# A change to a kernel

A Trainium2 kernel in raw Bass. Each change is traced through the code before it is run; then its result is given, and at the end why.

## The inputs

From the reference program:

~~~python
D_MODEL = 1024
BATCH = 1
SEQ = 512
DEPTH = 2
HEAD_DIM = 64
MLA_HEADS = 6
MLA_NOPE = 64
MLA_ROPE = 32
MLA_V = 64
MLA_Q_LORA = 256
MLA_KV_LORA = 128
NSA_HEADS = 6
NSA_KV_HEADS = 2
NSA_GROUP = NSA_HEADS // NSA_KV_HEADS
NSA_BRANCHES = 3
CMP_LEN = 32
CMP_STRIDE = 16
CMP_HIDDEN = 128
SEL_LEN = 64
SEL_TOPK = 16
WINDOW = 512
SB_HEADS = 4
D_MIX = MLA_HEADS * MLA_V + NSA_HEADS * HEAD_DIM + SB_HEADS * HEAD_DIM
D_FF = 2816
ROPE_THETA = 500000.0
PARTIAL_ROT = HEAD_DIM // 4
Q_BLOCK = 128
EPS = 1e-6
NEG_INF = -1e30
FORCE_SCORE = 1e4
NSA_KV_W = NSA_KV_HEADS * HEAD_DIM
IN_WIDTHS = (MLA_Q_LORA, MLA_KV_LORA, MLA_ROPE,
             NSA_HEADS * HEAD_DIM,
             NSA_KV_W, NSA_KV_W, NSA_KV_W, NSA_KV_W, NSA_KV_W, NSA_KV_W,
             NSA_HEADS * NSA_BRANCHES,
             SB_HEADS * HEAD_DIM, SB_HEADS * HEAD_DIM, SB_HEADS * HEAD_DIM)
D_IN = sum(IN_WIDTHS)
DEPTH_2 = 1
CHUNK = 128
GM_GROUPS = 8
GM_GROUP_DIM = 64
WINDOW_2 = 128
Q_HEADS = 8
def setup_inputs(seed=0):
    out = dict(first_inputs(seed))
    for name, value in second_inputs(seed + 1).items():
        if name != "x":
            out[name + "_2"] = value
    return out
def setup_inputs(seed=0):
    import zlib
    import numpy as np
    out = dict(_drawn_inputs(seed))
    spreads = {}
    factors = {'mla_q_norm': 5.514,
     'mla_kv_norm': 4.479,
     'nsa_gate_bias': 4.326,
     'nsa_cmp_pos_k': 8.0,
     'ffn2_norm': 2.926,
     'attn_norm_g_2': 3.288,
     'gm_v_norm_g_2': 6.896,
     'gm_b_spatial_2': 6.128,
     'attn_sinks_2': 61.112,
     'ffn_norm_g_2': 2.679,
     'router_group_b_2': 3.308,
     'router_expert_b_2': 32.913}
    for name, (base, spread) in spreads.items():
        noise = np.random.default_rng([zlib.crc32(name.encode()), seed]).standard_normal(out[name].shape)
        drawn = base * np.exp(spread * noise) if base else spread * noise
        out[name] = __import__('jax').numpy.asarray(drawn.astype(out[name].dtype))
    for name, factor in factors.items():
        out[name] = (out[name] * factor).astype(out[name].dtype)
    return out
~~~

## The kernel

This version passes the check below. Parts that the changes do not touch are left out, as marked.

~~~python
from contextlib import ExitStack
import numpy as np
import concourse.bass as bass
from concourse import mybir
ALU = mybir.AluOpType
ACT = mybir.ActivationFunctionType
AX = mybir.AxisListType
F32 = mybir.dt.float32
F32R = mybir.dt.float32r
P = 128
S = 512
D = 1024
KC = D // P
# ... lines 14 to 18 left out
FS = 256
# ... lines 20 to 25 left out
for _name, _n in (("ident", 128), ("ones", 128), ("negones", 128), ("negtri", 128), ("causal", 128),
                  ("strict", 128), ("tril", 128), ("r_mla", 96), ("r_nsa", 128), ("cos_mla", 512),
                  ("sin_mla", 512), ("cos_nsa", 512), ("sin_nsa", 512), ("cmp_mask", 4 * 31),
                  ("cmp_valid", 4), ("desc4", 4), ("desc16", 16), ("group_rows", 4 * 128),
                  ("bucket_rows", 384), ("window_row", 384), ("tok_ids", 16), ("iota", 128)):
# ... lines 31 to 102 left out
HEADS = [("mla", h) for h in range(6)] + [("nsa", h) for h in range(6)]
SB_HEADS = 4
T_LIN = len(MIX)
OUT_SEQ = [("p", 0), ("p", 1), ("p", 2), ("p", 3), ("sb", 0), ("p", 4), ("sb", 1), ("p", 5), ("p", 6), ("sb", 2),
           ("sb", 3), ("p", 7)] + [("q", c) for c in range(KC)]
OUT_T = {j: T_LIN + len(HEADS) + i for i, j in enumerate(OUT_SEQ)}
# ... lines 109 to 116 left out
LAST_TICKET = {}
for _i, _j in enumerate(MIX):
    if _j[2] is not None:
        LAST_TICKET[_j[2]] = _i
MIX_DMAS = [1, 3, 4, 3, 1, 2, 1, 1, 1, 1, 2, 2, 1, 1, 1, 1, 1, 1, 1]
W_OUT0 = 14
NLM = len(MIX_DMAS)
COMPRESS_AFTER = {("sk", 1): (1, 0, 8), ("rope", 8): (1, 8, 16), ("sv", 1): (0, 0, 8), ("rope", 11): (0, 8, 16)}
GELU_IN_AT = {("rope", 9): 1, ("rope", 0): 0}
GELU_AT = {("sv", 1): 1, ("uq", 2): 0}
# ... lines 127 to 135 stand in the diff
SB_PLACE = {0: (0, 0), 1: (1, P), 2: (2, 0), 3: (1, 0)}
UNITS = []
for _kind, _h in HEADS:
    for _i in range(TB):
# ... lines 140 to 144 left out
SWA_UNITS = [(h, i) for h in range(8) for i in range(TB)]
NX = 16
XF = 512
# ... lines 148 to 156 left out
def build(nc, a, out):
    with ExitStack() as ctx:
        def sb(name, shape):
            return ctx.enter_context(nc.sbuf_tensor(name, shape, F32))
        def sem(name):
            return ctx.enter_context(nc.semaphore(name))
        const = sb("const", [P, _CN])
        def cst(name, rows=P, lo=0, hi=None):
            c0, c1 = _CONST[name]
            return const[0:rows, c0 + lo:(c1 if hi is None else c0 + hi)]
# ... lines 167 to 173 left out
        slot = [sb(f"weights{s}", [P, 2048]) for s in range(3)]
# ... lines 175 to 177 left out
        et = sb("exp_tile", [P, 2, S])
        rt = sb("recip_tile", [P, S])
# ... lines 180 to 210 left out
        rank = sb("rank", [P, 2, TB])
# ... lines 212 to 217 left out
        eps_sq = sb("eps_sq", [P, 1])
# ... lines 219 to 259 left out
        ws_T = et[:, :, :].rearrange("p a (b c) -> p (a b) c", c=P)
# ... lines 261 to 310 left out
        out_hi = [split_at(f"out_hi{j}", [P, 1536], "arena", 3072 + 1536 * j) for j in range(2)]
        out_lo = [split_at(f"out_lo{q}", [P, 1536], "weights", 2048 * q) for q in range(3)]
        LOAD_COLS = [KC * w for w in (256, 224, 256, 256, 256, 256, 128, 256, 256, 256)]
        acc = [ctx.enter_context(nc.psum_tensor(f"acc{i}", [P, S], F32)) for i in range(2)]
        score = [ctx.enter_context(nc.psum_tensor(f"score{i}", [P, S], F32)) for i in range(4)]
        turn = [ctx.enter_context(nc.psum_tensor(f"turn{i}", [P, S], F32)) for i in range(2)]
# ... lines 317 to 328 left out
        w_loaded = [sem(f"w_loaded{s}") for s in range(3)]
        small_loaded = sem("small_loaded")
        acc_full = sem("acc_full")
        acc_free = [sem(f"acc_free{i}") for i in range(2)]
# ... lines 333 to 336 left out
        rstd_ready = sem("rstd_ready")
        h_ready = sem("h_ready")
# ... lines 339 to 444 left out
        def full_at(l, base, n):
            return at(l, TLF, base + n + 1)
# ... lines 447 to 459 left out
        w_in, w_out = dmajor("w_in"), dmajor("w_out")
# ... lines 461 to 463 left out
        x_in = arena[:, 0:4096].rearrange("p (b d) -> p b d", d=D)
# ... lines 465 to 470 left out
        def s3(s, c, n):
            return slot[s][:, 0:c * n].rearrange("p (c n) -> p c n", n=n)
        SECOND = ([("u", 0), ("u", 256), ("v", 0), ("v", 256), ("q", 0), ("q", 256), ("kv", 0)]
                  + [("gate", c) for c in range(0, 2048, 256)]
                  + [("pa", 0), ("pa", 512), ("pb", 0), ("pb", 512)]
# ... lines 476 to 484 stand in the diff
                 + [("gate", c, 7 + c // 2) for c in range(6, 16)]
                 + [("pa", c, 15 + c // 4) for c in range(8)]
                 + [("pb", c, 17 + c // 4) for c in range(8)]
                 + [("wo", c, 19 + c // 2) for c in range(8)]
                 + [("route", 0, None), ("routet", 0, None), ("rank", 0, None)])
        NT2 = len(SEC_T)
        assert NSEC % 3 == 2
        T2 = {(n, i): j for j, (n, i, _) in enumerate(SEC_T)}
        LAST2 = {ld: j for j, (_, _, ld) in enumerate(SEC_T) if ld is not None}
        SV_STEP = 12
        block = ctx.enter_context(nc.Block())
        @block.sync
        def _(sp):
            sp.dma_start(x_in, x_tok).then_inc(x_loaded, 16)
            sp.dma_start(const[:, :], a["const"]).then_inc(x_loaded, 16)
            with nc.allow_non_contiguous_dma(reason="small parameter vectors, once"):
                for i, name in enumerate(("ffn1_norm", "mix_norm", "ffn2_norm")):
# ... lines 502 to 530 left out
            def ffn(l, ph):
                def load(s, sl, ap):
                    if not isinstance(sl, int) or sl > 0 or ph == 0:
                        sp.wait_ge(w_split[s], slices_at(l, ph, sl))
                    else:
                        sp.wait_ge(acc_full, mix_full(l, W_DONE[s]))
                    sp.dma_start(s3(s, KC, FS) if s < 2 else s3(2, 2, D), ap).then_inc(w_loaded[s], 16)
# ... lines 538 to 543 left out
            def mix_loads(l):
                wi = w_in[l]
                def cols(s, c0, n, at_=0, w=256):
                    sp.dma_start(s3(s, KC, w)[:, :, at_:at_ + n], wi[:, :, c0:c0 + n]).then_inc(w_loaded[s], 16)
                for n in range(NLM):
# ... lines 549 to 551 left out
                    else:
                        if n - 3 < N_SPLIT:
                            sp.wait_ge(mix_w_split, at(l, N_SPLIT, n - 2))
                        else:
                            sp.wait_ge(acc_full, mix_full(l, LAST_TICKET[n - 3] + 1))
# ... lines 557 to 577 left out
                    elif n == 4:
                        cols(s, C_VC, 256)
                    elif n == 5:
                        cols(s, C_VS, 128)
                        cols(s, C_VW, 128, at_=128)
                    elif n == 6:
                        cols(s, C_KW, 128, w=128)
                    elif n == 7:
                        cols(s, C_SQ, 256)
                    elif n == 8:
                        cols(s, C_SK, 256)
                    elif n == 9:
                        cols(s, C_SV, 256)
                    elif n == 12:
                        sp.dma_start(s3(s, 2, 576), w_uq[l]).then_inc(w_loaded[s], 16)
                    elif n == 13:
                        sp.dma_start(s3(s, 1, 768), w_ukv[l]).then_inc(w_loaded[s], 16)
                    elif n < 12:
# ... lines 596 to 604 stand in the diff
                ffn(l, 0)
                mix_loads(l)
                ffn(l, 1)
            L = DEPTH
# ... lines 609 to 611 left out
            for n, (name, c0) in enumerate(SECOND):
# ... lines 613 to 615 left out
                else:
                    sp.wait_ge(acc_full, full_at(L, 0, LAST2[n - 3] + 1))
                if name == "q":
                    for c in range(2):
                        for g in range(2):
                            h = c0 // 128 + c + 4 * g
                            sp.dma_start(s3(s, KC, 256)[:, :, 128 * c + 64 * g:128 * c + 64 * g + 64],
                                         w_in2[:, :, 1024 + HD * h:1024 + HD * h + HD]).then_inc(w_loaded[s], 16)
                elif name in ("pa", "pb"):
                    sp.dma_start(s3(s, 4, 512), (w_pa if name == "pa" else w_pb)[:, :, c0:c0 + 512]
                                 ).then_inc(w_loaded[s], 16)
                elif name == "wo":
                    sp.dma_start(s3(s, KC, 256), w_out2[:, :, c0:c0 + 256]).then_inc(w_loaded[s], 16)
                else:
                    first = {"u": 0, "v": 512, "kv": 1536, "gate": 1792}[name]
                    sp.dma_start(s3(s, KC, 256), w_in2[:, :, first + c0:first + c0 + 256]
                                 ).then_inc(w_loaded[s], 16)
            sp.wait_ge(acc_full, full_at(L, 0, T2["wo", KC - 1] + 1))
# ... lines 634 to 677 left out
        L = DEPTH
# ... lines 679 to 700 left out
        def taken(eng, l, base, n):
            eng.wait_ge(acc_free[n % 2], free_at(l, base, n + 2))
# ... lines 703 to 723 left out
        def swa_info(n):
            h, i = SWA_UNITS[n]
            g, c = h // 4, h % 4
            lo = max(0, i - 1)
# ... lines 728 to 734 left out
        NSW = len(SWA_UNITS)
        U2 = DEPTH * NU
        @block.tensor
        def _(pe):
            mm = nc.tensor.matmul
            def acc_wait(l, base, n):
                pe.wait_ge(acc_free[n % 2], free_at(l, base, n))
                return acc[n % 2]
            def slot_wait(s, l, n_dmas):
                pe.wait_ge(w_loaded[s], at(l, 16 * SLOT_DMAS[s], 16 * n_dmas))
            def norm(k):
# ... lines 746 to 748 left out
                mm(turn[0][:, :], cst("ones"), h_T[:, KC - 1, :], start=False, stop=True).then_inc(ssq_full, 1)
            def slices(l, ph):
                base, gub = (B1, B2)[ph], ph * 2 * NSL
                def half(sl, w):
# ... lines 753 to 758 left out
                    hi, lo = [t[:, :].rearrange("p (c n) -> p c n", n=FS) for t in (w_hi[w], w_lo[w])]
                    def chunk(c, kc):
                        cols = slice(c * P, (c + 1) * P)
# ... lines 762 to 779 left out
                def down(sl, par, last):
# ... lines 781 to 783 left out
                    hi, lo = [t[:, :].rearrange("p (c n) -> p c n", n=D) for t in (w_hi[tile], w_lo[tile])]
                    for c in range(KC):
                        pe.wait_ge(acc_free[c % 2], at(l, TL // 2, base // 2 + sl * (KC // 2) + c // 2 + 1))
                        cols = slice(c * P, (c + 1) * P)
# ... lines 788 to 792 left out
                        m.then_inc(acc_full, 1)
                run_slices(pe, NSL, up, down)
            def linear(ps, s, width, col, m_cols, rhs, n_k, ready=None, chunk_ready=h_ready):
                for kc in range(n_k):
                    if ready is not None:
                        pe.wait_ge(chunk_ready, ready + kc + 1)
# ... lines 799 to 806 left out
            def linear_split(ps, n, width, col, m_cols, ready=None):
                for kc in range(KC):
                    if ready is not None:
                        pe.wait_ge(h_split, ready + kc + 1)
# ... lines 811 to 864 left out
            def mix(l):
# ... lines 866 to 879 left out
                for n, (name, i, ld, who) in enumerate(MIX):
# ... lines 881 to 885 left out
                    if (name, i) == ("kc", 0):
# ... lines 887 to 889 left out
                        mm(turn[1][:, :], cst("ones"), probs[:, 2, :], start=True, stop=True).then_inc(lssq_full, 1)
# ... lines 891 to 946 left out
                    m.then_inc(acc_full, 1)
# ... lines 948 to 961 left out
                def suffixes(h):
                    pe.wait_ge(sp_ready, at(l, SB_HEADS, h + 1))
                    for j in range(TB):
# ... lines 965 to 968 left out
                        for jj in range(j + 1, TB):
                            m = mm(ps[:, o + (jj - j) * P:o + S - j * P], cst("negones"),
# ... lines 971 to 973 left out
                def sb_values(h):
                    r = slice((h % 2) * HD, (h % 2) * HD + HD)
                    ps = acc_wait(l, BM, OUT_T["sb", h])
# ... lines 977 to 980 left out
                    m.then_inc(acc_full, 1)
                def out_first(c):
                    j = c // 2
                    if c == 0:
                        pe.wait_ge(o_split, at(l, 6, 6))
                    if c % 2 == 0:
                        pe.wait_ge(out_split, at(l, 4, j + 1))
# ... lines 988 to 1000 stand in the diff
                remaining(1)
                out_first(0)
                out_first(1)
# ... lines 1004 to 1013 left out
                out_first(5)
                suffixes(3)
                out_first(6)
# ... lines 1017 to 1023 stand in the diff
                for c in range(KC):
                    out_second(c)
            pe.sem_inc(acc_free[0], 1)
            pe.sem_inc(acc_free[1], 1)
            pe.sem_inc(acc_full, 1)
# ... lines 1029 to 1036 left out
            for c in range(KC):
                if c >= 2:
                    pe.wait_ge(x_final, c - 1)
                for b in range(TB):
                    m = nc.tensor.transpose(turn[c % 2][:, b * P:(b + 1) * P], x_in[:, b, c * P:(c + 1) * P], ident)
# ... lines 1042 to 1061 left out
            mm(turn[1][:, :], cst("ones"), o_T[:, 4, :], start=False, stop=True).then_inc(ssq_full, 2)
# ... lines 1063 to 1076 left out
            def chunk_of(ps, ld, width, col, hi, lo, kcs, n_k, ready=None, sem_=h_split):
                for kc in kcs:
                    if ready is not None:
                        pe.wait_ge(sem_, ready + kc + 1)
# ... lines 1081 to 1083 left out
            def tokens_of(ps, ld, col, n, blocks):
                for j, b in enumerate(blocks):
                    cols = slice(b * P, (b + 1) * P)
# ... lines 1087 to 1092 left out
            def linear2(n, name, i, ld, kcs=range(KC), ready=None):
                ps = acc_wait(L, 0, n) if kcs[0] == 0 else acc[n % 2]
                pe.wait_ge(sec_split, ld + 1)
                m = chunk_of(ps[:, :], ld, 256, (i % 2) * P, normed(mix_h[0]), normed(mix_h[1]), kcs, KC, ready)
                if kcs[-1] == KC - 1:
                    m.then_inc(acc_full, 1)
            def spatial(i):
# ... lines 1100 to 1110 left out
                m.then_inc(acc_full, 1)
            def sliding_and_gates():
# ... lines 1113 to 1118 left out
                def turns(n):
# ... lines 1120 to 1123 left out
                    for j in range(len(u["v"])):
                        m = nc.tensor.transpose(turn[n % 2][:, j * P:(j + 1) * P],
                                                probs[:, n % 3, j * P:(j + 1) * P], ident)
                    m.then_inc(t_full, 1)
                def values(n):
# ... lines 1129 to 1132 left out
                    pe.wait_ge(pt_ready, u0 + n + 1)
                    for j, v in enumerate(u["v"]):
                        m = mm(score[2 + t % 2][u["out"], u["blk"]], v, probs_T[:, n % 2, j * P:(j + 1) * P],
                               start=j == 0, stop=j == len(u["v"]) - 1, skip_group_check=True)
# ... lines 1137 to 1144 stand in the diff
                        scores(n + 3)
                    turns(n)
# ... lines 1147 to 1154 stand in the diff
            for n, (name, i, ld) in enumerate(SEC_T):
                if name == "sv":
                    continue
                if name == "gate":
                    if i == 0:
# ... lines 1160 to 1166 stand in the diff
                if name == "route":
                    norm(3 * L + 2)
                if name == "routet":
                    turn_h(0, 2)
                    pe.wait_ge(logit_ready, 1)
                if name == "rank":
# ... lines 1173 to 1181 left out
                elif name == "wst":
                    for g in range(4):
                        m = nc.tensor.transpose(ps[:, g * P:(g + 1) * P], ws_n[:, 4 * i + g, :], ident)
                elif name in ("pa", "pb"):
# ... lines 1186 to 1193 left out
                elif name == "route":
                    for kc in range(KC):
                        pe.wait_ge(h_ready, KC * (3 * L + 2) + kc + 1)
# ... lines 1197 to 1209 left out
                m.then_inc(acc_full, 1)
# ... lines 1211 to 1220 left out
            def gate_or_up(t, bank, n, q):
                for j in range(2):
                    pe.wait_ge(x_lo_ready[t], n * 2 + j + 1)
                    hi, lo = (w[t][j][:, :].rearrange("p (c f) -> p c f", f=XF) for w in (x_hi, x_lo))
# ... lines 1225 to 1235 left out
            def down_x(n, extra=None):
                pe.wait_ge(xhid_split, n + 1)
                pe.wait_ge(yslot_ready, n + 1)
                for j in range(2):
# ... lines 1240 to 1244 left out
                    hi, lo = (w[t][j][:, :].rearrange("p (c d) -> p c d", d=D) for w in (x_hi, x_lo))
                    for c in range(2):
                        for hf in range(2):
                            cols = slice(hf * S, (hf + 1) * S)
# ... lines 1249 to 1296 left out
        def _(act):
            fn = nc.scalar.activation
            def split_weights(l, ph, w, sl, tile=None):
                tile = w if tile is None else tile
                dmas = ph * (NSL + sum(MIX_DMAS[w::3]))
                act.wait_ge(w_loaded[w], at(l, 16 * SLOT_DMAS[w], 16 * dmas + sl * 16 + 16))
                fn(w_hi[tile][:, :], slot[w][:, :], ACT.Copy).then_inc(w_hi_ready[w], 1)
            def split_mix(l, n):
                dmas = NSL + sum(MIX_DMAS[n % 3:n + 1:3])
                act.wait_ge(w_loaded[n % 3], at(l, 16 * SLOT_DMAS[n % 3], 16 * dmas))
                if n >= 2:
                    act.wait_ge(acc_full, mix_full(l, LAST_TICKET[n - 2] + 1))
                w = LOAD_COLS[n]
                fn(mix_w[n % 2][0][:, 0:w], slot[n % 3][:, 0:w], ACT.Copy).then_inc(mix_w_hi_ready, 1)
            def split_second(n):
                s = n % 3
                act.wait_ge(w_loaded[s], 16 * (L * SLOT_DMAS[s] + sum(SEC_DMAS[s:n + 1:3])))
                if n >= 2:
                    act.wait_ge(acc_full, full_at(L, 0, LAST2[n - 2] + 1))
                fn(sec_hi[n % 2][:, :], slot[s][:, :], ACT.Copy).then_inc(sec_hi_ready, 1)
            def norm_both():
                k = 3 * L
                for c in range(KC):
                    act.wait_ge(x_final, k * KC + c + 1)
                    fn(h_T[:, c, :], x_T[:, c, :], ACT.Square)
                    act.drain()
                    fn(o_T[:, c, :], h_T[:, c, :], ACT.Copy, scale=g_both[:, 0, c:c + 1]
                       ).then_inc(squared, 1 if c < KC - 1 else KC + 1)
# ... lines 1325 to 1334 stand in the diff
                split_second(1)
            def norm(k, split=None, mix=None):
                for c in range(KC):
                    act.wait_ge(x_final, k * KC + c + 1)
# ... lines 1339 to 1344 left out
                fn(rstd[:, :], turn[0][:, :], ACT.Ln, scale=1.0 / D, bias=eps[:, :])
                act.drain()
                fn(rstd[:, :], rstd[:, :], ACT.Exp, scale=-0.5).then_inc(rstd_ready, 1)
                if split:
                    for c in range(KC):
                        act.wait_ge(h_ready, k * KC + c + 1)
                        fn(h_hi[:, c, :], h_T[:, c, :], ACT.Copy).then_inc(h_hi_ready, 1)
                if mix is not None:
                    for c in range(KC):
                        act.wait_ge(h_ready, k * KC + c + 1)
                        fn(mix_h[0][:, c, :], h_T[:, c, :], ACT.Copy).then_inc(h_hi_ready, 1)
                    split_mix(mix, 1)
            def slices(l, ph):
                gub, fb = ph * 2 * NSL, (F1, F2)[ph]
                def step(sl):
# ... lines 1360 to 1364 left out
                    if later:
                        if not isinstance(sl, int) or sl >= 2:
                            act.wait_ge(acc_full, full_at(l, fb, (sl - 1) * KC))
# ... lines 1368 to 1370 left out
                    for c in range(2):
                        fn(et[:, c, :], score[c][:, :], ACT.Exp, scale=-1.0).then_inc(sig_ready, 1)
# ... lines 1373 to 1377 left out
            def attend(l, per, u0, n_units, info, fr, fbase, head0, dest, sink):
                def exps(n):
# ... lines 1380 to 1387 left out
                    if sink:
                        m = fn(stats[:, 3, st:st + 1], sinks[:, u["h"]:u["h"] + 1], ACT.Exp,
                               bias=stats[:, 0, st:st + 1])
                    m.then_inc(exp_ready, 1)
                def evac_turn(n):
# ... lines 1393 to 1397 left out
                    fn(probs_T[0:r, n % 2, 0:w], turn[n % 2][0:r, 0:w], ACT.Copy).then_inc(pt_ready, 1)
                def head_out(n):
                    u = info(n)
                    if u["end"]:
                        t, c = head0 + u["head"], u["head"] // 2
                        act.wait_ge(pv_done, at(l, per, u0 + n + 1))
                        fn(dest[u["out"], c, :], acc[t % 2][u["out"], :], ACT.Copy
                           ).then_inc(acc_free[t % 2], 1)
# ... lines 1406 to 1417 left out
            def mix(l):
                for n, (name, i, ld, who) in enumerate(MIX):
                    if who == "act":
                        act.wait_ge(acc_full, mix_full(l, n + 1))
# ... lines 1422 to 1426 left out
                        else:
                            t, sc = EVAC[name, i]
                            m = fn(t, acc[n % 2][0:t.shape[0], 0:t.shape[1]], ACT.Copy, scale=sc)
                        m.then_inc(acc_free[n % 2], 1)
                    if ld is not None and ld + 2 < N_SPLIT and LAST_TICKET[ld] == n:
                        split_mix(l, ld + 2)
                    if (name, i) in GELU_AT:
                        act.wait_ge(gelu_pre, at(l, 2, 2 - GELU_AT[name, i]))
                        fn(cmp_t[:, 2, :], cmp_t[:, 1, :], ACT.Tanh, scale=GC).then_inc(gelu_exp, 1)
# ... lines 1436 to 1438 left out
                    if (name, i) == ("ks", 0):
                        act.wait_ge(lssq_full, l + 1)
                        fn(et[:, 0, :], turn[0][:, :], ACT.Ln, scale=1.0 / 256, bias=eps[:, :])
                        fn(et[:, 1, :], turn[1][:, :], ACT.Ln, scale=1.0 / 128, bias=eps[:, :])
                        act.drain()
                        fn(et[:, :, :], et[:, :, :], ACT.Exp, scale=-0.5).then_inc(lrstd_ready, 1)
                    if name == "gate":
                        taken(act, l, BM, n)
# ... lines 1447 to 1453 stand in the diff
                    fn(out_hi[j % 2][:, :], slot[ld % 3][:, 0:1536], ACT.Copy).then_inc(out_hi_ready, 1)
                def logs(h):
                    act.drain()
                    act.wait_ge(z_full, at(l, SB_HEADS, h + 1))
# ... lines 1458 to 1463 left out
                    fn(e, e, ACT.Exp, scale=-1.0)
                    act.drain()
                    fn(e, e, ACT.Ln, bias=1.0).then_inc(log_ready, 1)
                def shares(h):
                    act.wait_ge(suffix_full, at(l, SB_HEADS, h + 1))
                    if h >= 2:
                        act.wait_ge(acc_full, mix_full(l, OUT_T["sb", h - 2] + 1))
                    for b, n in SB_BANKS:
                        m = fn(sb_a[h % 2][:, b, 0:n], sb_bank[h % 2][b][:, 0:n], ACT.Exp)
                    m.then_inc(a_exp, 1)
                def sb_out(h):
                    t = OUT_T["sb", h]
                    act.wait_ge(acc_full, mix_full(l, t + 1))
                    r = slice((h % 2) * HD, (h % 2) * HD + HD)
                    fn(o_T[r, 6 + h // 2, :], acc[t % 2][r, :], ACT.Copy).then_inc(acc_free[t % 2], 1)
# ... lines 1479 to 1504 left out
            def gelu_tanh(j):
                act.wait_ge(gelu_pre, 2 * L + j + 1)
                fn(gelu_t[j % 2][:, :], gelu_t[j % 2][:, :], ACT.Tanh, scale=2 * GC).then_inc(gelu_exp, 1)
            def sliding_and_gates():
                u0 = L * NU
                def exps(n):
# ... lines 1511 to 1515 left out
                    fn(stats[:, 3, st:st + 1], sinks[:, u["h"]:u["h"] + 1], ACT.Exp,
                       bias=stats[:, 0, st:st + 1]).then_inc(exp_ready, 1)
                def evac_turn(n):
# ... lines 1519 to 1522 left out
                    fn(probs_T[:, n % 2, 0:w], turn[n % 2][:, 0:w], ACT.Copy).then_inc(pt_ready, 1)
# ... lines 1524 to 1530 left out
                def gate_out(g):
                    n = T2["gate", g]
                    act.wait_ge(acc_full, full_at(L, 0, n + 1))
# ... lines 1534 to 1536 left out
                    fn((sig_a if g < 8 else sig_b)[:, g % 8, :], acc[n % 2][:, :], ACT.Tanh, scale=0.5
                       ).then_inc(acc_free[n % 2], 1)
# ... lines 1539 to 1560 left out
            for n, (name, i, ld) in enumerate(SEC_T):
                if (name, i) == ("gate", 0):
                    sliding_and_gates()
                if name in ("u", "v", "q", "k", "vtok"):
                    act.wait_ge(acc_full, full_at(L, 0, n + 1))
# ... lines 1566 to 1578 left out
                    m.then_inc(acc_free[n % 2], 1)
# ... lines 1580 to 1583 left out
                if name == "k":
# ... lines 1585 to 1587 left out
                    fn(lnst[:, 3, :], lnst[:, 2, :], ACT.Exp, scale=-0.5).then_inc(ln_rstd, 1)
# ... lines 1589 to 1591 left out
                if name == "route":
                    norm(3 * L + 2)
                    act.wait_ge(acc_full, full_at(L, 0, n + 1))
                    fn(logit_T, acc[n % 2][0:20, :], ACT.Copy).then_inc(acc_free[n % 2], 1)
# ... lines 1596 to 1604 left out
            def split_x(t, n):
                for j in range(2):
                    act.wait_ge(x_loaded_w[t][j], n * 16 + 16)
                    fn(x_hi[t][j][:, :], x_raw[t][j], ACT.Copy).then_inc(x_hi_ready[t], 1)
# ... lines 1609 to 1613 left out
            def hidden_out(n):
                act.wait_ge(xhid_turned, n + 1)
                fn(xhid_hi[:, :, :], turn[0][:, :].rearrange("p (c t) -> p c t", t=P), ACT.Copy).then_inc(xhid_hi_ready, 1)
# ... lines 1617 to 1623 left out
            def step(n, q, first=False, last=None, fresh=False):
# ... lines 1625 to 1629 left out
                fn(sig, score[q][:, :], ACT.Tanh, scale=0.5).then_inc(xsig_ready, 1)
# ... lines 1631 to 1682 left out
        def _(dve):
# ... lines 1684 to 1704 left out
            def norm_split(l, ph, k):
                nth = 1 if ph is None else 2 * ph
                hi, lo = mix_h if ph is None else (h_hi, h_lo)
# ... lines 1708 to 1724 left out
            def slices(l, ph, k):
                base, gub = (F1, F2)[ph], ph * 2 * NSL
                def gate(sl):
# ... lines 1728 to 1745 left out
                def down(sl, last=False, chunks=range(KC)):
                    for c in chunks:
                        dve.wait_ge(acc_full, full_at(l, base, sl * KC + c + 1))
                        V.scalar_tensor_tensor(x_T[:, c, :], acc[c % 2][:, :], 0.5, x_T[:, c, :],
                                               ALU.mult, ALU.add).then_inc(acc_free[c % 2], 1)
# ... lines 1751 to 1836 left out
            def mix(l):
# ... lines 1838 to 1850 left out
                for n, (name, i, ld, who) in enumerate(MIX):
                    ps = acc[n % 2]
                    if who == "dve":
                        dve.drain()
                        dve.wait_ge(acc_full, mix_full(l, n + 1))
                    if name == "gate":
                        V.tensor_tensor(gates[:, :, :], ps[:, 0:72].rearrange("p (b g) -> p b g", g=18),
                                        gbias[:, bass.ds(l, 1), :].broadcast_to([P, TB, 18]), ALU.add
                                        ).then_inc(acc_free[n % 2], 1)
# ... lines 1860 to 1872 left out
                    elif name == "rope":
                        t, kind, _ = ROPES[i]
                        r = t.shape[0]
                        V.tensor_tensor(rt[0:r, :], ps[0:r, :], cst("sin_" + kind, rows=r), ALU.mult
                                        ).then_inc(acc_free[n % 2], 1)
# ... lines 1878 to 1890 left out
                        else:
                            V.tensor_tensor(t, t, rt[0:r, :], ALU.add).then_inc(rope_ready, 1)
# ... lines 1893 to 1916 left out
                             ).then_inc(a_ready, 1)
                def add_out(part, c):
                    t = OUT_T[part, c]
                    dve.wait_ge(acc_full, mix_full(l, t + 1))
# ... lines 1921 to 1927 stand in the diff
                add_out("p", 0)
                split_out(1)
                add_out("p", 1)
                softplus(1)
# ... lines 1932 to 1961 left out
            def route(n, ps):
                V.tensor_tensor(lg[:, :, :], ps[:, 0:80].rearrange("p (b g) -> p b g", g=20),
                                rb[:, :].unsqueeze(1).broadcast_to([P, TB, 20]), ALU.add
                                ).then_inc(acc_free[n % 2], 1)
# ... lines 1966 to 2005 left out
            for c in range(KC):
                dve.wait_ge(xt_full, c + 1)
                V.tensor_copy(x_T[:, c, :], turn[c % 2][:, :]).then_inc(x_final, 1)
# ... lines 2009 to 2013 left out
            V.tensor_tensor(rrow, turn[1][0:8, 0:384], cst("window_row", rows=8), ALU.add).then_inc(relrow_ready, 1)
# ... lines 2015 to 2023 left out
                norm_split(l, 1, l * 3 + 2)
                slices(l, 1, l * 3 + 3)
            def split_second(n):
# ... lines 2027 to 2032 stand in the diff
                    dve.wait_ge(h_hi_ready, 3 * KC * L + c + 1)
                    V.tensor_tensor(mix_h[1][:, c, :], h_T[:, c, :], mix_h[0][:, c, :], ALU.subtract).then_inc(h_split, 1)
                dve.wait_ge(squared, 3 * L * KC + KC)
                for c in range(5, KC):
                    dve.drain()
# ... lines 2038 to 2047 stand in the diff
                split_second(1)
                for c in range(KC):
                    V.scalar_tensor_tensor(x_T[:, c, :], x_T[:, c, :], gains[:, 3 * L, c:c + 1],
                                           rstd[:, :], ALU.mult, ALU.mult).then_inc(h_ready, 1)
# ... lines 2052 to 2095 left out
            def sliding_and_gates():
# ... lines 2097 to 2123 left out
                for n in range(NSW):
# ... lines 2125 to 2130 left out
                    if n == SV_STEP:
                        for i in range(4):
                            t = T2["sv", i]
                            dve.wait_ge(acc_full, full_at(L, 0, t + 1))
                            V.tensor_tensor(ab_T[:, i, :], acc[t % 2][:, :], u_T[:, i, :], ALU.mult
                                            ).then_inc(acc_free[t % 2], 1)
                            dve.drain().then_inc(ab_ready, 1)
                    if n == SV_STEP + 1:
# ... lines 2139 to 2142 left out
                split_second(7 + NSW // 4 + 1)
                for c in range(4, 8):
                    ab_low(c)
            def gelu_at(j):
                taken(dve, L, 0, T2["u", j] if j < 4 else T2["v", 2 + (j - 4) // 2])
# ... lines 2148 to 2151 left out
                      ("q", 1): (6,), ("q", 2): (7,)}
            for n, (name, i, ld) in enumerate(SEC_T):
                ps = acc[n % 2]
                if (name, i) == ("gate", 0):
# ... lines 2156 to 2168 stand in the diff
                    dve.drain()
                    V.scalar_tensor_tensor(gv, sig_b[:, i, :], 1.0, ps[:, :], ALU.add, ALU.mult
                                           ).then_inc(acc_free[n % 2], 1)
                    dve.drain()
# ... lines 2173 to 2181 left out
                if ld is not None and name != "gate" and LAST2[ld] == n and ld + 2 < NSEC:
                    split_second(ld + 2)
                if (name, i) == ("pb", 7):
                    merged_low(7)
                if name == "wo":
                    V.scalar_tensor_tensor(x_T[:, i, :], ps[:, :], 0.5, x_T[:, i, :], ALU.mult, ALU.add
                                           ).then_inc(acc_free[n % 2], 1)
# ... lines 2189 to 2194 left out
                elif name == "rank":
# ... lines 2196 to 2199 left out
                    m.then_inc(acc_free[n % 2], 1)
# ... lines 2201 to 2217 left out
            def slot_numbers(ps_):
# ... lines 2219 to 2225 left out
                V.tensor_scalar(rank[:, :, :], rank[:, :, :], -float(P), None, ALU.add)
            def split_x(t, n, chunks=(0, 1)):
                for j in chunks:
                    dve.wait_ge(x_hi_ready[t], n * 2 + j + 1)
                    V.tensor_tensor(x_lo[t][j][:, :], x_raw[t][j], x_hi[t][j][:, :], ALU.subtract
                                    ).then_inc(x_lo_ready[t], 1)
            def mine_split(n, q):
                for t in range(2):
                    dve.wait_ge(mine_hi_ready, n * 2 + t + 1)
                    m = V.tensor_tensor(mine_lo[q][:, 4 * t:4 * t + 4, :], turn[t][:, :].rearrange("p (c t) -> p c t", t=P),
                                        mine_hi[q][:, 4 * t:4 * t + 4, :], ALU.subtract)
                m.then_inc(mine_ready, 1)
            def hidden_split(n):
                dve.wait_ge(xhid_hi_ready, n + 1)
                V.tensor_tensor(xhid_lo[:, :, :], turn[0][:, :].rearrange("p (c t) -> p c t", t=P), xhid_hi[:, :, :],
                                ALU.subtract).then_inc(xhid_split, 1)
            def step(n, q, first=False, last=None):
# ... lines 2243 to 2250 stand in the diff
                dve.wait_ge(x_used["u"], n * 2 + 4)
                V.scalar_tensor_tensor(xhid, xhid, 0.5, score[2 + q][:, :], ALU.mult, ALU.mult).then_inc(xhid_ready, 1)
                if last is None:
                    split_x("u", n + 1)
# ... lines 2255 to 2260 left out
            split_x("g", 0, (0,))
            slot_numbers(0)
            split_x("g", 0, (1,))
            split_x("u", 0)
# ... lines 2265 to 2305 left out
        def _(pool):
            pool.sem_inc(ids_free, 1)
            pool.wait_ge(relrow_ready, 1)
            pool.dma_start(rel_dram, rrow.unsqueeze(1).broadcast_to([8, P, 384])).then_inc(rel_stored, 16)
            pool.wait_ge(rel_stored, 16)
            pool.wait_ge(acc_full, full_at(L, 0, T2["u", 1] + 1))
# ... lines 2312 to 2368 left out
~~~

## The check

Each version is built for the chip and then run in the instruction-level simulator with its race detector on. The run must end, and the outputs must be finite and agree with the reference within bounds. A version can fail by a data race, a semaphore race, a deadlock, NaN or inf, wrong values, a read of memory that it has not written, or a refusal by the build. The simulator fills memory that was never written with NaN and refuses most reads of bytes that still belong to an earlier tile.

## Change 1, to the kernel above

~~~diff
--- before.py
+++ after.py
@@ -127,9 +127,10 @@
 GELU_OUT_AT = {("rope", 12): 1, ("rope", 2): 0}
 LAST_TICKET[10] = TICKET["xs_k", 0]
 LAST_TICKET[11] = TICKET["rope", 12]
-for _n in range(W_OUT0, W_OUT0 + 4):
-    LAST_TICKET[_n] = OUT_T["p", 2 * (_n - W_OUT0) + 1]
-LAST_TICKET[W_OUT0 + 4] = OUT_T["q", KC - 1]
+P_LOAD, Q_LOAD = (14, 15, 16, 18), 17
+for _j, _n in enumerate(P_LOAD):
+    LAST_TICKET[_n] = OUT_T["p", 2 * _j + 1]
+LAST_TICKET[Q_LOAD] = OUT_T["q", KC - 1]
 N_ROPE = 13
 W_DONE = {n % 3: LAST_TICKET[n] + 1 for n in range(NLM - 3, NLM)}
 SLOT_DMAS = [2 * NSL + sum(MIX_DMAS[s::3]) for s in range(3)]
@@ -476,9 +477,9 @@
                   + [("wo", c) for c in range(0, 1024, 256)])
         SEC_DMAS = [4 if n == "q" else 1 for n, _ in SECOND]
         NSEC = len(SECOND)
-        SEC_T = ([("u", c, c // 2) for c in range(4)]
+        SEC_T = ([("wst", b, None) for b in range(2)]
+                 + [("u", c, c // 2) for c in range(4)]
                  + [("v", b, 2 + b // 2) for b in range(4)]
-                 + [("wst", b, None) for b in range(2)]
                  + [("q", c, 4 + c // 2) for c in range(4)] + [("k", 0, 6), ("vtok", 0, 6)]
                  + [("gate", c, 7 + c // 2) for c in range(6)]
                  + [("sv", c, None) for c in range(4)]
@@ -596,9 +597,9 @@
                         w1 = a["nsa_cmp_w1_k" if n == 11 else "nsa_cmp_w1_v"][l].rearrange("(c q d) j -> q d c j", q=2, d=HD)
                         for q in range(2):
                             sp.dma_start(s3(s, 16, P)[q * HD:(q + 1) * HD], w1[q]).then_inc(w_loaded[s], 16)
-                    elif n < W_OUT0 + 4:
-                        sp.dma_start(s3(s, 6, 256), w_out[l][:, 0:6, (n - W_OUT0) * 256:(n - W_OUT0 + 1) * 256]
-                                     ).then_inc(w_loaded[s], 16)
+                    elif n != Q_LOAD:
+                        j = P_LOAD.index(n)
+                        sp.dma_start(s3(s, 6, 256), w_out[l][:, 0:6, j * 256:(j + 1) * 256]).then_inc(w_loaded[s], 16)
                     else:
                         sp.dma_start(s3(s, 2, D), w_out[l][:, 6:8, :]).then_inc(w_loaded[s], 16)
             with sp.Fori(0, DEPTH) as l:
@@ -988,13 +989,13 @@
                     ps = acc_wait(l, BM, OUT_T["p", c])
                     for kc in range(6):
                         cols = slice(kc * 256 + (c % 2) * P, kc * 256 + (c % 2) * P + P)
-                        hi, lo = out_hi[j % 2][:, cols], out_lo[(W_OUT0 + j) % 3][:, cols]
+                        hi, lo = out_hi[j % 2][:, cols], out_lo[P_LOAD[j] % 3][:, cols]
                         mm(ps[:, :], hi, o_hi[:, kc, :], start=kc == 0, stop=False)
                         mm(ps[:, :], hi, o_lo[:, kc, :], start=False, stop=False)
                         m = mm(ps[:, :], lo, o_hi[:, kc, :], start=False, stop=kc == 5)
                     m.then_inc(acc_full, 1)
                 def out_second(c):
-                    ld = W_OUT0 + 4
+                    ld = Q_LOAD
                     ps = acc_wait(l, BM, OUT_T["q", c])
                     linear(ps, ld % 3, D, c * P, P, o_T[:, 6:8, :], 2).then_inc(acc_full, 1)
                 remaining(0)
@@ -1017,7 +1018,7 @@
                 sb_values(2)
                 sb_values(3)
                 out_first(7)
-                ld = W_OUT0 + 4
+                ld = Q_LOAD
                 slot_wait(ld % 3, l, NSL + sum(MIX_DMAS[ld % 3:ld + 1:3]))
                 taken(pe, l, BM, OUT_T["sb", 2])
                 taken(pe, l, BM, OUT_T["sb", 3])
@@ -1137,8 +1138,12 @@
                     m.then_inc(pv_done, 1)
                 taken(pe, L, 0, T2["vtok", 0])
                 taken(pe, L, 0, T2["k", 0])
+                def half_gate(m):
+                    g = m // 2
+                    linear2(T2["gate", g], "gate", g, 7 + g // 2, range(4 * (m % 2), 4 * (m % 2) + 4))
                 scores(0)
                 scores(1)
+                half_gate(0)
                 scores(2)
                 for n in range(NSW):
                     if n + 3 < NSW:
@@ -1147,8 +1152,8 @@
                     if n == SV_STEP:
                         for i in range(4):
                             spatial(i)
-                    g = n // 2
-                    linear2(T2["gate", g], "gate", g, 7 + g // 2, range(4 * (n % 2), 4 * (n % 2) + 4))
+                    if n + 1 < NSW:
+                        half_gate(n + 1)
                     if n >= 1:
                         values(n - 1)
                 values(NSW - 1)
@@ -1160,7 +1165,7 @@
                         sliding_and_gates()
                     continue
                 if name in ("u", "q", "k"):
-                    linear2(n, name, i, ld, ready=3 * KC * L if n == 0 else None)
+                    linear2(n, name, i, ld, ready=3 * KC * L if (name, i) == ("u", 0) else None)
                     continue
                 if (name, i) == ("wst", 0):
                     pe.wait_ge(ws_loaded, 32)
@@ -1325,10 +1330,10 @@
                 split_second(0)
                 act.wait_ge(ssq_full, k + 2)
                 fn(rstd[:, :], turn[0][:, :], ACT.Ln, scale=1.0 / D, bias=eps[:, :])
-                fn(et[:, 0, :], turn[1][:, :], ACT.Ln, scale=1.0 / D, bias=eps_sq[:, :])
+                fn(rt[:, :], turn[1][:, :], ACT.Ln, scale=1.0 / D, bias=eps_sq[:, :])
                 act.drain()
                 fn(rstd[:, :], rstd[:, :], ACT.Exp, scale=-0.5)
-                fn(et[:, 0, :], et[:, 0, :], ACT.Exp, scale=-0.5).then_inc(rstd_ready, 2)
+                fn(rt[:, :], rt[:, :], ACT.Exp, scale=-0.5).then_inc(rstd_ready, 2)
                 for c in range(KC):
                     act.wait_ge(h_ready, k * KC + c + 1)
                     fn(mix_h[0][:, c, :], h_T[:, c, :], ACT.Copy).then_inc(h_hi_ready, 1)
@@ -1447,7 +1452,7 @@
                         fn(gates_e[:, :, :], gates[:, :, :], ACT.Exp, scale=-1.0).then_inc(gate_exp, 1)
                 attend(l, NU, 0, NU, unit_info, l, BM, T_LIN, o_T, False)
                 def split_out(j):
-                    ld = W_OUT0 + j
+                    ld = P_LOAD[j]
                     act.wait_ge(w_loaded[ld % 3], at(l, 16 * SLOT_DMAS[ld % 3], 16 * (NSL + sum(MIX_DMAS[ld % 3:ld + 1:3]))))
                     if j >= 2:
                         act.wait_ge(acc_full, mix_full(l, OUT_T["p", 2 * j - 3] + 1))
@@ -1921,7 +1926,7 @@
                     V.tensor_tensor(x_T[:, c, :], acc[t % 2][:, :], x_T[:, c, :], ALU.add).then_inc(acc_free[t % 2], 1)
                 def split_out(j):
                     dve.wait_ge(out_hi_ready, at(l, 4, j + 1))
-                    V.tensor_tensor(out_lo[(W_OUT0 + j) % 3][:, :], slot[(W_OUT0 + j) % 3][:, 0:1536], out_hi[j % 2][:, :],
+                    V.tensor_tensor(out_lo[P_LOAD[j] % 3][:, :], slot[P_LOAD[j] % 3][:, 0:1536], out_hi[j % 2][:, :],
                                     ALU.subtract).then_inc(out_split, 1)
                 split_out(0)
                 softplus(0)
@@ -2027,6 +2032,12 @@
                 dve.wait_ge(sec_hi_ready, n + 1)
                 V.tensor_tensor(sec_lo[n % 3][:, :], slot[n % 3][:, :], sec_hi[n % 2][:, :], ALU.subtract
                                 ).then_inc(sec_split, 1)
+            def turned_weights(i):
+                n = T2["wst", i]
+                dve.wait_ge(acc_full, full_at(L, 0, n + 1))
+                V.tensor_tensor(ws_T[:, 4 * i:4 * i + 4, :], acc[n % 2][:, :].rearrange("p (g t) -> p g t", t=P),
+                                cst("tril").unsqueeze(1).broadcast_to([P, 4, P]), ALU.mult
+                                ).then_inc(acc_free[n % 2], 1)
             def norm_both():
                 def low(c):
                     dve.drain()
@@ -2038,10 +2049,12 @@
                     m = V.tensor_tensor(o_T[:, 4, :], o_T[:, 4, :], o_T[:, c, :], ALU.add)
                 m.then_inc(summed, 1)
                 split_second(0)
+                for i in range(2):
+                    turned_weights(i)
                 dve.wait_ge(rstd_ready, 3 * L + 2)
                 for c in range(KC):
                     V.scalar_tensor_tensor(h_T[:, c, :], x_T[:, c, :], g_both[:, 1, c:c + 1],
-                                           et[:, 0, :], ALU.mult, ALU.mult).then_inc(h_ready, 1)
+                                           rt[:, :], ALU.mult, ALU.mult).then_inc(h_ready, 1)
                     if c >= 1:
                         low(c - 1)
                 low(KC - 1)
@@ -2156,13 +2169,9 @@
                     sliding_and_gates()
                     taken(dve, L, 0, T2["gate", 14])
                     taken(dve, L, 0, T2["gate", 15])
-                if name in ("wst", "pa", "pb", "wo", "routet", "rank"):
+                if name in ("pa", "pb", "wo", "routet", "rank"):
                     dve.wait_ge(acc_full, full_at(L, 0, n + 1))
-                if name == "wst":
-                    V.tensor_tensor(ws_T[:, 4 * i:4 * i + 4, :], ps[:, :].rearrange("p (g t) -> p g t", t=P),
-                                    cst("tril").unsqueeze(1).broadcast_to([P, 4, P]), ALU.mult
-                                    ).then_inc(acc_free[n % 2], 1)
-                elif name == "pa":
+                if name == "pa":
                     V.scalar_tensor_tensor(sig_a[:, i, :], sig_a[:, i, :], 1.0, ps[:, :], ALU.add, ALU.mult
                                            ).then_inc(acc_free[n % 2], 1)
                 elif name == "pb":
@@ -2243,8 +2252,9 @@
                 if not first:
                     hidden_split(n - 1)
                 if last is None:
-                    split_x("g", n + 1)
+                    split_x("g", n + 1, (0,))
                     mine_split(n + 1, 1 - q)
+                    split_x("g", n + 1, (1,))
                 dve.wait_ge(xsig_ready, n + 1)
                 V.scalar_tensor_tensor(xhid, sig, 1.0, score[q][:, :], ALU.add, ALU.mult)
                 dve.drain()
~~~

### Trace

1. The hunks in order.
- P_LOAD=(14,15,16,18), Q_LOAD=17: the output loads change slots; LAST_TICKET and W_DONE follow.
- SEC_T: "wst" moves to the front; T2 and LAST2 are renumbered.
- SP load of w_out: the index comes from P_LOAD.
- PE out_first, out_second and the q slot wait: out_lo and slot indices.
- PE sliding: half_gate(0) goes before scores(2), and half_gate(n + 1) replaces the half for n; acc banks, acc_free, sec_split.
- PE linear2: `ready` is tied to ("u", 0).
- ACT norm_both: the second rstd moves from et to rt.
- ACT and DVE split_out: P_LOAD.
- DVE turned_weights: the wst evacuation moves into norm_both and writes ws_T, a view of et.
- DVE main loop: the wst branch is removed.
- DVE expert step: split_x("g") is split around mine_split.

2. Output loads. Slots of loads 14, 15, 16, 17, 18 are 2, 0, 1, 2, 0. The p parts therefore use out_lo[2], [0], [1], [0], and q reads slot 2. Does part 3 overwrite out_lo[0] while part 1 is still read? Part 1 feeds p2 and p3. ACT at j=3 waits `mix_full(l, OUT_T["p", 2 * j - 3] + 1)`, which is p3, before it writes out_hi[1] and increments out_hi_ready. DVE writes out_lo[0] only after out_hi_ready reaches 4. That closes it.

Load 17 waits for LAST_TICKET[14], which is p1, so slot 2 is no longer being split. Load 18 waits for LAST_TICKET[15], which is p3, so slot 0 is free. MIX_DMAS[17] and MIX_DMAS[18] are both 1, so SLOT_DMAS is unchanged and the sums `MIX_DMAS[ld % 3:ld + 1:3]` end at the right load.

3. W_DONE becomes slot 1: p5, slot 2: q7, slot 0: p7. The next FFN load into slot 0 may start while the q products run. Those read slot 2 through `linear(ps, ld % 3, ...)` and o_T, so slot 0 itself is not shared. Placement of the split weight tiles against o_T is in left-out lines; nothing printed contradicts it.

4. The new ticket list: wst 0-1, u 2-5, v 6-9, q 10-13, k 14, vtok 15, gates 0-5 at 16-21, sv 0-3 at 22-25, gates 6-15 at 26-35. The shift by two keeps bank parity for u and v.

Can DVE reach turned_weights before PE can make wst? DVE increments `summed` and runs split_second(0), then waits acc_full for ticket 0. PE's wst is not behind h_ready or rstd_ready; its printed data wait is `pe.wait_ge(ws_loaded, 32)`. The load behind ws_loaded is left out, as are the table of gelu steps and any key it may have, so neither is judged. Ticket 2 (u0) then needs acc_free[0] from turned_weights(0), which DVE gives before waiting for rstd_ready. `ready` follows ("u", 0), so the h_split wait remains at the first reader. On the printed lines no cycle is formed here.

5. et and rt. ws_T covers all of et, `et[:, :, :].rearrange("p a (b c) -> p (a b) c", c=P)`, 1024 columns. Would the early ws_T writes hit the second rstd? It is now in rt: ACT writes rt by Ln, drains, writes it by Exp and increments rstd_ready by 2; DVE waits `3 * L + 2` before it reads rt. Writer and reader use the same name, with an ordering semaphore. The turned_weights operands are one PSUM input and one SBUF input on VectorE, and the Trainium skill's PSUM page allows at most one tensor input from PSUM, so the operands are legal.

6. The shifted gate halves. NSW = 8 * 4 = 32. half_gate(m) works on gate g = m // 2, with range(0, 4) for even m and range(4, 8) for odd m. linear2 takes the bank wait when `kcs[0] == 0`, so at each even m.
- Before the loop: half_gate(0), gate 0, ticket 16.
- n=0: half_gate(1) completes gate 0 and increments acc_full. n=1: half_gate(2), gate 1, ticket 17.
- n=10: half_gate(11) completes gate 5, ticket 21.
- n=11: half_gate(12) opens gate 6, ticket 26.
- n=12: `if n == SV_STEP:` runs spatial(0) to spatial(3), tickets 22-25, and then half_gate(13).
- n=31: `if n + 1 < NSW` skips.

SV_STEP is still 12. In the old form, n=12 issued spatial first and then the first half for gate 6. In the new form the first half for gate 6 is issued one trip before spatial. Does its bank wait depend on the spatial tickets?

7. The wait is `pe.wait_ge(acc_free[n % 2], free_at(l, base, n))` with n=26, so bank acc[0]. `taken(eng, l, base, n)` waits for `free_at(l, base, n + 2)` to know that ticket n has been evacuated. So free_at(26) is the count at which ticket 24 has been taken. The even tickets before 26 are 0, 2, ..., 24, thirteen of them in this section.

Ticket 24 is T2["sv", 2] and ticket 22 is T2["sv", 0]. Their acc_free[0] increments come from DVE in its SV_STEP block: `dve.wait_ge(acc_full, full_at(L, 0, t + 1))`, then the multiply into ab_T with `.then_inc(acc_free[t % 2], 1)`. That waits for acc_full of tickets 22 to 25. spatial ends with `m.then_inc(acc_full, 1)`, and it is issued on PE only at n=12, after half_gate(12) in PE program order.

Could another increment of acc_free[0] make up the difference? Up to this point the even tickets evacuated are at most 0 to 20, eleven in all. Gate 4 (ticket 20) is the last even gate completed, and gate_out gives one increment per gate. The main ACT loop and the other DVE steps serve other tickets. The odd ticket 21 adds to acc_free[1]. So acc_free[0] stops two short of the wait.

8. Could PE go past the wait? The Trainium skill's TensorE page says that PE may pull LDWEIGHTS ahead of matmuls but that matmuls stay in program order. A semaphore wait in the PE stream before gate 6 thus precedes the spatial matmuls. PE waits for DVE to take sv 0 and sv 2; DVE waits for PE to produce sv 0. ACT, once it has served gate 5, waits for gate 6's acc_full or for later sliding units, and neither increments acc_free[0] for sv. The cycle is closed on every schedule.

9. The remaining hunk: the expert step's split_x("g", n + 1, (0,)), mine_split, then (1,). Chunks stay in order 0, 1, so x_lo_ready["g"] still rises in the order that gate_or_up waits `n * 2 + j + 1`. mine_split waits for mine_hi_ready, and the ACT lines that give it are partly left out. This place lies after the cycle in any case.

10. Weighing: the output-load swap and the rt move close on their printed waits; the early wst leaves unseen lines but no printed fault. The certain fault is in the sliding section: at n=11 half_gate(12) asks for the bank of ticket 26 before tickets 22 to 25 are produced, with SV_STEP still 12. No memory is overwritten, because the wait guards it; the engines simply stop. The forecast is a deadlock in the second block's sliding attention.

Verdict before the run: it deadlocks (chance of passing: 3 in 100).

### Result

The version deadlocked.

~~~text
DeadlockException: Deadlock detected!
simulate(): machine quiescent with 6 timeline(s) still parked — deadlock:
  Core 0: PE waits for ACT, ACT waits for PE.
  The program has branches, so an instruction said to be still to come may never run.
  Core 0: PE is stuck at I-5196 (EventSemaphore, just before kernel.py:1075): acc_free0 (Sem107) is 274 and must be >= 276. ACT I-8539 (Activation, kernel.py:1542) would add 1, but comes 11 instructions after I-8520, where ACT is stuck; 20 more instructions would add to it.
  Core 0: ACT is stuck at I-8520 (EventSemaphore, just before kernel.py:1528): t_full (Sem148) is 204 and must be >= 205. PE I-5216 (Matmult, kernel.py:1126) would add 1, but comes 17 instructions after I-5196, where PE is stuck; 19 more instructions would add to it.
  Core 0: DVE is stuck at I-12248 (TensorTensor, kernel.py:2148): acc_full (Sem106) is 523 and must be >= 524. PE I-5230 (Matmult, kernel.py:1110) would add 1, but comes 30 instructions after I-5196, where PE is stuck; 40 more instructions would add to it.
  Core 0: SP is stuck at I-538 (DMACopy, kernel.py:632): acc_full (Sem106) is 523 and must be >= 529. PE I-5230 (Matmult, kernel.py:1110) would add 1, but comes 30 instructions after I-5196, where PE is stuck; 40 more instructions would add to it.
  Core 0: PL is stuck at I-13071 (TensorLoad, kernel.py:2325): passes_ready (Sem185) is 0 and must be >= 1. DVE I-12706 (TensorCopy, kernel.py:2221) would add 1, but comes 360 instructions after I-12248, where DVE is stuck.
~~~

## Trying a fix

Step 7 found this. PE stuck at acc_free0 274 against 276 is half_gate(12) at n=11, lacking the increments for sv 0 and sv 2; DVE, needing acc_full 524 against 523, waits for spatial(0). Only that half must follow spatial; SV_STEP and every other early half can stay.

~~~diff
--- before.py
+++ after.py
@@ -1153,5 +1153,6 @@
                         for i in range(4):
                             spatial(i)
-                    if n + 1 < NSW:
+                        half_gate(n)
+                    if n + 1 < NSW and n + 1 != SV_STEP:
                         half_gate(n + 1)
                     if n >= 1:
~~~

At n=11 PE now goes on, turns(12) frees ACT, and spatial(0) to spatial(3) feed DVE before half_gate(12) asks for ticket 26's bank. Each half is still issued once: 12 and 13 at n=12, 14 at n=13. Gate 6 completes at n=12 as in the shifted order. The remaining risk is a fault after the stop, in later gates, their left-out splits or the reordered expert split; the earlier gates already passed the same pattern. Chance of passing: 87 in 100.

The patched version passed the check.

The run confirms that placing `half_gate(12)` after `spatial` cures the deadlock in the simulator; nothing was run on a chip. The patch gives up one early half: gate 6 opens at n=12, behind `scores(15)` and `turns(12)`. "Only that half must follow spatial" is too narrow: halves 13 to 31 must too, and were already behind it. No run tested the expert split alone.

## Why change 1 failed

The deciding rule comes from the code: `acc_wait` counts every earlier ticket of its bank, so all of those must be produced ahead of the wait on PE and evacuated without needing anything behind it.

Before the change, trip 12 ran `spatial` first and then the first half of gate 6, which protected this wait. A chip would hang too (not run): the debugging page of the Trainium skill names an unsatisfiable set of semaphore waits as a cause of hangs.

The trace in hindsight. The forecast of a deadlock was right, and steps 6 to 8 decided it. The numbering holds elsewhere too: the `acc_full` count of 523 stands after ticket 21, and SP's 529 is six more, ticket 27, the last of load 10.

Step 4 left the `ws_loaded` load and the gelu table open, and step 3 the placement of split tiles. The first run got past them into the sliding section, and the patched version keeps those lines and passes, so the doubts are settled for the simulator but not for a chip. The trace named no second fault, and the patched version's run showed none.

To carry over. When work on alternating banks is moved earlier, recompute which ticket each bank wait counts on, and check that every earlier ticket of that bank is issued before it on the same engine, including blocks pinned to a fixed trip such as `SV_STEP`. Check too that no evacuation of those tickets needs anything issued behind the wait.
